# A change to a kernel

A Trainium2 kernel in Tile. Each change is traced through the code before it is run; then its result is given, and at the end why.

## The inputs

From the reference program:

~~~python
D_MODEL = 1024
BATCH = 1
SEQ = 512
DEPTH = 1
HEAD_DIM = 64
BLOCK = 128
N_META = 16
META_PAD = BLOCK - N_META
WINDOW = 128
ROPE_THETA = 10000.0
RMS_EPS = 1e-6
NEG_INF = -1e30
SWA_Q_HEADS = 16
SWA_KV_HEADS = 4
SWA_GROUP = SWA_Q_HEADS // SWA_KV_HEADS
SWA_WIDTH = SWA_Q_HEADS * HEAD_DIM
DIFF_HEADS = 8
DIFF_V_DIM = 2 * HEAD_DIM
DIFF_WIDTH = DIFF_HEADS * DIFF_V_DIM
D_FF = ((8 * D_MODEL // 3 + 255) // 256) * 256
QA_COLS = SWA_Q_HEADS * HEAD_DIM
KA_COLS = SWA_KV_HEADS * HEAD_DIM
VA_COLS = SWA_KV_HEADS * HEAD_DIM
QB_COLS = DIFF_HEADS * 2 * HEAD_DIM
KB_COLS = DIFF_HEADS * 2 * HEAD_DIM
VB_COLS = DIFF_WIDTH
GATE_COLS = 2 * D_MODEL
IN_COLS = QA_COLS + KA_COLS + VA_COLS + QB_COLS + KB_COLS + VB_COLS + GATE_COLS
kernel_name = "hybrid_swa_sink_diffattn_gated_encoder"
_drawn_inputs = setup_inputs
def setup_inputs(seed: int = 0) -> dict:
    key = jax.random.key(seed)
    ks = jax.random.split(key, 20)
    f32 = jnp.float32
    def nrm(k, shape, scale):
        return jax.random.normal(k, shape, f32) * scale
    def gain(k, shape):
        return 1.0 + 0.02 * jax.random.normal(k, shape, f32)
    return {
        "x": nrm(ks[0], (BATCH, SEQ, D_MODEL), 1.0),
        "meta_tokens": nrm(ks[1], (N_META, D_MODEL), 1.0),
        "pre_mix_gain": gain(ks[2], (DEPTH, D_MODEL)),
        "w_in": nrm(ks[3], (DEPTH, D_MODEL, IN_COLS), D_MODEL ** -0.5),
        "b_gate": nrm(ks[4], (DEPTH, GATE_COLS), 0.1),
        "attn_sink": nrm(ks[5], (DEPTH, SWA_Q_HEADS), 0.5),
        "lambda_q1": nrm(ks[6], (DEPTH, HEAD_DIM), 0.1),
        "lambda_k1": nrm(ks[7], (DEPTH, HEAD_DIM), 0.1),
        "lambda_q2": nrm(ks[8], (DEPTH, HEAD_DIM), 0.1),
        "lambda_k2": nrm(ks[9], (DEPTH, HEAD_DIM), 0.1),
        "diff_subln_gain": gain(ks[10], (DEPTH, DIFF_V_DIM)),
        "w_branch_swa": nrm(ks[11], (DEPTH, SWA_WIDTH, D_MODEL), SWA_WIDTH ** -0.5),
        "w_branch_diff": nrm(ks[12], (DEPTH, DIFF_WIDTH, D_MODEL), DIFF_WIDTH ** -0.5),
        "w_out": nrm(ks[13], (DEPTH, D_MODEL, D_MODEL), D_MODEL ** -0.5),
        "post_mix_gain": gain(ks[14], (DEPTH, D_MODEL)),
        "pre_ffn_gain": gain(ks[15], (DEPTH, D_MODEL)),
        "w_ffn_in": nrm(ks[16], (DEPTH, D_MODEL, 2 * D_FF), D_MODEL ** -0.5),
        "w_ffn_out": nrm(ks[17], (DEPTH, D_FF, D_MODEL), D_FF ** -0.5),
        "post_ffn_gain": gain(ks[18], (DEPTH, D_MODEL)),
    }
def setup_inputs(seed=0):
    import zlib
    import numpy as np
    out = dict(_drawn_inputs(seed))
    spreads = {}
    factors = {'attn_sink': 62.024,
     'lambda_k2': 8.0,
     'diff_subln_gain': 2.922,
     'post_mix_gain': 3.476,
     'pre_ffn_gain': 3.403,
     'post_ffn_gain': 17.949,
     'lambda_q1': 3.443}
    for name, (base, spread) in spreads.items():
        noise = np.random.default_rng([zlib.crc32(name.encode()), seed]).standard_normal(out[name].shape)
        drawn = base * np.exp(spread * noise) if base else spread * noise
        out[name] = __import__('jax').numpy.asarray(drawn.astype(out[name].dtype))
    for name, factor in factors.items():
        out[name] = (out[name] * factor).astype(out[name].dtype)
    return out
~~~

## The kernel

This version passes the check below. Parts that the changes do not touch are left out, as marked.

~~~python
from contextlib import ExitStack
import numpy as np
import concourse.bass as bass
import concourse.tile as tile
from concourse import mybir
F32 = mybir.dt.float32
F32R = mybir.dt.float32r
BF16 = mybir.dt.bfloat16
AF = mybir.ActivationFunctionType
ALU = mybir.AluOpType
AX = mybir.AxisListType
PSUM = bass.MemoryType.PSUM
P = 128
D = 1024
KT = D // P
NTOK = 512
NMETA = 16
EXT = NTOK + NMETA
HALF = EXT // 2
KX = EXT + NMETA
DFF = 2816
NFF = DFF // P
LAMBDA_INIT = 0.8 - 0.6 * 1.0
EPS = 1e-6
class Order:
    def __init__(self):
        self.t = 0.0
        self.flags = {}
        self.pend = []
    def flag(self, name):
        self.flags[name] = self.t
    def after(self, *names, lat=0.0):
        f = self.flags
        return lambda: max([f[n] for n in names], default=0.0) + lat if all(n in f for n in names) else None
    def later(self, delay, cost, fn):
        self.pend.append((self.t + delay, cost, fn))
# ... lines 37 to 74 left out
    def __init__(self, tag=None, mk=None):
        self.tag, self.mk, self.tile, self.slot = tag, mk, None, None
        self.users, self.writers, self.left = [], [], 0
    @property
    def t(self):
        if self.tile is None:
            self.tile = self.mk()
        return self.tile
class Task:
    def __init__(self, n, eng, cost, fn, prio, port, land):
        self.n, self.eng, self.cost, self.fn, self.prio, self.port, self.land = n, eng, cost, fn, prio, port, land
        self.deps, self.alloc, self.bufs, self.done, self.start = set(), [], [], None, None
class Plan:
    SLACK = {-1: 0.0, 0: 0.0, 1: 0.4, 2: 1.5, 3: 2.0, 4: 3.0, 5: 6.0, 6: 8.0, 7: 15.0}
    AFTER = dict(PE=0.22, ACT=0.07, DVE=0.07, POOL=0.12, SP=0.1)
    def __init__(self, tags):
        self.slots = {t: [0.0] * n for t, n in tags.items()}
        self.tasks, self.sigs, self.bufs, self.last = [], {}, [], {}
    def buf(self, tag=None, mk=None):
        b = Buf(tag, mk)
        self.bufs.append(b)
        return b
    def held(self, tag, tile):
        b = self.buf(tag)
        b.tile = tile
        b.slot = self.slots[tag].index(0.0)
        self.slots[tag][b.slot] = None
        return b
    def ready(self, b, t):
        k = Task(-1, "SP", 0.0, None, 0, False, 0.0)
        k.start = k.done = t
        b.writers.append(k)
# ... lines 107 to 133 left out
    def run(self):
# ... lines 135 to 138 left out
        while any(todo.values()):
            best = None
            for e, ks in todo.items():
# ... lines 142 to 168 left out
                if best is None or t < best[0]:
                    best = (t, k)
            assert best is not None, "tasks wait for each other: %s" % [
                (k.n, k.eng, k.fn.__qualname__, [b.tag for b in k.alloc]) for ks in todo.values() for k in ks
                if all(d.done is not None for d in k.deps)]
# ... lines 174 to 192 left out
def encoder(ctx, tc, I, out, dbg=None):
# ... lines 194 to 196 left out
    def dump(name, ap):
        if name in dbg:
            sp.dma_start(out=dbg[name], in_=ap)
    const = ctx.enter_context(tc.tile_pool(name="const", bufs=1))
    wp = ctx.enter_context(tc.tile_pool(name="wp", bufs=3))
    big = ctx.enter_context(tc.tile_pool(name="big", bufs=1))
    def sub_hi(lo, src, hi, eng=None):
        (eng or dve).tensor_tensor(out=lo, in0=src, in1=hi.bitcast(F32), op=ALU.subtract)
    def split(hi, lo, src, scale=None, eng=None):
        if scale is None:
            act.copy(out=hi, in_=src)
            sub_hi(lo, src, hi, eng)
        else:
            act.activation(out=hi, in_=src, func=AF.Copy, scale=scale)
            dve.scalar_tensor_tensor(out=lo, in0=src, scalar=scale, in1=hi.bitcast(F32),
                                     op0=ALU.mult, op1=ALU.subtract)
    nw = [0]
    def load_w(src, k=KT, dst=None):
        raw = wp.tile([P, k, D // k], F32, tag="wr", name="wr", bufs=RB)
        sp.dma_start(out=raw, in_=src.rearrange("p (k c) -> p k c", k=k))
        if dst is None:
            dst = [wp.tile([P, k, D // k], F32R, tag=t, name=t) for t in ("wh", "wl")]
# ... lines 219 to 226 left out
    def mm_t(n):
        return max(0.109, n / 2400.0 + 0.0135)
    def mm3(ps, a, b, first, last, **more):
        ah, al = a
        bh, bl = b
        pe.matmul(out=ps, lhsT=ah, rhs=bh, start=first, stop=False, **more)
        pe.matmul(out=ps, lhsT=ah, rhs=bl, start=False, stop=False, **more)
        pe.matmul(out=ps, lhsT=al, rhs=bh, start=False, stop=last, **more)
    def proj_g(ps, w, x, c0, c1):
        for k in range(KT):
            mm3(ps, (w[0][:, k, :], w[1][:, k, :]), (x[0][:, k, c0:c1], x[1][:, k, c0:c1]),
                k == 0, k == KT - 1)
            yield 3 * mm_t(c1 - c0), 0.0
    def proj(*a):
        for _ in proj_g(*a):
            pass
    def rsqrt_cols(pl, ss, n, scale, tag, extra=None, bufs=1):
        m = ss.shape[1]
        v, h, y, z = (pl.tile([P, m], F32, tag=tag + c, name=tag + c, bufs=bufs) for c in "vhyz")
# ... lines 246 to 258 left out
    ident = const.tile([P, P], F32, name="ident")
    ones = const.tile([P, P], F32R, name="ones")
    vec = const.tile([P, 8 + 16 + 16 + 3], F32, name="vec")
    hb = const.tile([P, 16], F32, name="hb")
    nsink = const.tile([P, 16], F32, name="nsink")
    g08 = const.tile([P, 1], F32, name="g08")
    nlam = const.tile([P, 1], F32, name="nlam")
    qsc = const.tile([P, 1], F32, name="qsc")
    mhalf = const.tile([P, 8], F32, name="mhalf")
    epsc = const.tile([P, 1], F32, name="epsc")
    mgain = vec[:, 0:8]
    low, sign = vec[:, 41:42], vec[:, 42:43]
    zero = const.tile([P, 256], F32, name="zero")
    NB = 8
    LAT = dict(norm=8.32)
    RB = 3
    RT = 5
# ... lines 276 to 278 left out
    zp = ctx.enter_context(tc.tile_pool(name="zp", bufs=1))
    at = tc.tile_pool(name="at", bufs=1)
    atp = at.__enter__()
    rot = atp.tile([P, 3, EXT], F32, name="rot")
    rbc = atp.tile([P, EXT], F32, name="rbc")
    ps = ctx.enter_context(tc.tile_pool(name="ps", bufs=1, space=PSUM))
    swap = tc.tile_pool(name="sa", bufs=2, space=PSUM)
    sap = swap.__enter__()
    sd = []
    def s_one():
        return sap.tile([P, 512], F32, tag="Sw", name="Sw")
    def s_two(name):
        if not sd:
            swap.__exit__(None, None, None)
            sd.append(ctx.enter_context(tc.tile_pool(name="sd", bufs=1, space=PSUM)))
        return sd[0].tile([P, 2, 512], F32, tag="S", name=name)
    def pr_t(n=512):
        t = ps.tile([P, 512], F32, tag="pr", name="pr", bufs=3)
        return t[:, 0:n]
    def tr_t():
        return ps.tile([P, 512], F32, tag="tr", name="tr", bufs=2)
    start = tc.manual_schedule(engines={mybir.EngineType.DVE, mybir.EngineType.Activation, mybir.EngineType.SP})
    start.__enter__()
    warm = atp.tile([P, P], BF16, tag="rt", name="warm", bufs=RT)
    dve.memset(warm, 0.0)
    wps = ps.tile([P, 512], F32, tag="av", name="wps")
    for _ in range(60):
        pe.matmul(out=wps[:, 0:P], lhsT=warm, rhs=warm, start=True, stop=True)
    xh = big.tile([P, KT, EXT], F32R, tag="xh", name="xh")
    xl = big.tile([P, KT, EXT], F32R, tag="xl", name="xl")
    X = (xh, xl)
    xn = big.tile([P, 4, D], F32, tag="t1", name="xn")
    xm = big.tile([NMETA, D], F32, tag="oh", name="xm")
    sp.dma_start(out=vec, in_=I["vec"])
    xr = [zp.tile([P, 2, EXT], F32, tag="kk", name="xr", bufs=4) for _ in range(4)]
    def x_load(k):
        sp.dma_start(out=xr[k // 2][:, k % 2], in_=I["xT"][k])
    def x_split(k):
        r = xr[k // 2][:, k % 2]
        act.activation(out=xh[:, k, :], in_=r, func=AF.Copy, scale=mgain[:, k:k + 1])
        dve.scalar_tensor_tensor(out=xl[:, k, :], in0=r, scalar=mgain[:, k:k + 1],
                                 in1=xh[:, k, :].bitcast(F32), op0=ALU.mult, op1=ALU.subtract)
    def w_half(w, n, h):
        if h == 0:
            w.extend([wp.tile([P, KT, P], F32, tag="wr", name="wr", bufs=RB),
                      wp.tile([P, KT, P], F32R, tag="wh", name="wh"), wp.tile([P, KT, P], F32R, tag="wl", name="wl")])
        ks = slice(h * KT // 2, (h + 1) * KT // 2)
        sp.dma_start(out=w[0][:, ks], in_=I["w_in"][n].rearrange("p (k c) -> p k c", k=KT)[:, ks])
        split(w[1][:, ks], w[2][:, ks], w[0][:, ks])
# ... lines 328 to 339 left out
    wV = load_w(I["w_in"][2], dst=[atp.tile([P, KT, P], F32R, tag="p", name="wV", bufs=2) for _ in range(2)])
# ... lines 341 to 351 left out
    onesf = atp.tile([P, P], F32, tag="rt", name="onesf", bufs=RT)
# ... lines 353 to 366 left out
    ss = const.tile([P, 5], F32, name="ss")
    pool.memset(ss, 1.0)
    for t in range(5):
        src, n = (xn[:, t], P) if t < 4 else (xm, NMETA)
        jk = atp.tile([P, D], BF16, tag="rt", name="jk", bufs=RT)
# ... lines 372 to 376 left out
    kraw = [atp.tile([P, EXT], F32, tag="q", name="kraw", bufs=8) for _ in range(2)]
# ... lines 378 to 382 left out
    rps = ps.tile([P, 512], F32, tag="av", name="rps")
    for t in range(4):
        rb = atp.tile([P, P], F32, tag="rt", name="rb", bufs=RT)
        dve.tensor_copy(out=rb, in_=rst[:, t:t + 1].broadcast_to([P, P]))
        pe.transpose(out=rps[:, t * P:(t + 1) * P], in_=rb, identity=ident)
    rb = atp.tile([P, P], F32, tag="rt", name="rb", bufs=RT)
# ... lines 389 to 395 left out
    lt = atp.tile([P, 4, 64], F32, tag="rt", name="lt", bufs=RT)
    sp.dma_start(out=lt, in_=I["lam"])
    lj = atp.tile([P, 2, 64], F32, tag="rt", name="lj", bufs=RT)
    ls = const.tile([P, 2], F32, name="ls")
# ... lines 400 to 405 left out
    bd1 = atp.tile([P, 512], F32R, tag="rt", name="bdm", bufs=RT)
    for c in range(2):
        pool.tensor_copy(out=bd1[:, c * 256:(c + 1) * 256], in_=zero)
    mk1 = atp.tile([P, 416], F32, tag="rt", name="mk1", bufs=RT)
    mk2 = atp.tile([P, 400], F32, tag="rt", name="mk2", bufs=RT)
# ... lines 411 to 416 left out
    def sb(tag, shape, dt, name, n, pool_=None):
        return buf(tag, lambda: (pool_ or atp).tile(shape, dt, tag=tag, name=name, bufs=n))
    def bank(tag, n, name):
        return buf(tag, lambda: ps.tile([P, 512], F32, tag=tag, name=name, bufs=n))
# ... lines 421 to 434 left out
    def products(w, x, xb, c0, c1, dep=()):
        wh, wl = w
        pb = bank("pr", 3, "pr")
        for k in range(KT):
            T("PE", 3 * mm_t(c1 - c0),
              lambda k=k: mm3(pb.t[:, 0:c1 - c0], (wh.t[:, k, :], wl.t[:, k, :]),
                              (x[0][:, k, c0:c1], x[1][:, k, c0:c1]), k == 0, k == KT - 1),
              r=[wh, wl] + xb, w=[pb], dep=dep, prio=20 + nfill[0])
        return pb
    def rope_t(hl, pa, pb, c0, n, p0, o0, scale, more=False):
        ta = sb("ta", [P, 2, HALF], F32, "ta", 2)
        tb = sb("tb", [P, 2, HALF], F32, "tb", 1)
        m = 2 * n / 528.0
        def half(t, src, i):
            dve.tensor_tensor(out=t.t[:, :, 0:n], in0=src.t[:, p0:p0 + n].unsqueeze(1).broadcast_to([P, 2, n]),
                              in1=rot[:, i:i + 2, c0:c0 + n], op=ALU.mult)
        def low(o, n):
            dve.scalar_tensor_tensor(out=hl.t[:, :, 1, o:o + n], in0=ta.t[:, :, 0:n], scalar=scale,
                                     in1=hl.t[:, :, 0, o:o + n].bitcast(F32), op0=ALU.mult, op1=ALU.subtract)
        def high(o, n):
            act.activation(out=hl.t[:, :, 0, o:o + n], in_=ta.t[:, :, 0:n], func=AF.Copy, scale=scale)
# ... lines 456 to 460 left out
        parts = [(o0, n, m)] + [(EXT, NMETA, 0.06)] * more
# ... lines 462 to 465 left out
    def move(out, in_, r, w, dep=(), land=2.7):
        return T("SP", 0.6, lambda: sp.dma_start(out=out().bitcast(F32), in_=in_().bitcast(F32)), r=r, w=w, dep=dep,
                 prio=2, land=land)
    X_ = []
    w3 = [pl.held(t, x) for t, x in zip(("wh", "wl"), wV2)]
    def v_scaled(pv):
        vt = sb("vt", [P, EXT], F32, "VT", 1)
        for h in range(2):
            cs = slice(h * HALF, (h + 1) * HALF)
            T("DVE", 0.43, lambda h=h, cs=cs: dve.tensor_tensor(out=vt.t[:, cs], in0=pv[h].t[:, 0:HALF], in1=rbc[:, cs],
                                                               op=ALU.mult), r=[pv[h]], w=[vt], prio=4)
        return vt
# ... lines 478 to 488 left out
        def blocks():
            for b in range(4):
                pe.transpose(out=tr.t[:, b * P:(b + 1) * P], in_=vt.t[:, NMETA + b * P:NMETA + (b + 1) * P],
                             identity=ident)
        T("PE", 0.44, blocks, r=[vt], w=[tr], dep=dep, prio=8)
        return tr, tm
    def split_t(hi, lo, src, r, wh_, wl_, ca=0.59, cd=0.69, prio=1, chain=None):
        T("ACT", ca, lambda: act.copy(out=hi(), in_=src()), r=r, w=[wh_], prio=prio, chain=chain)
        T("DVE", cd, lambda: sub_hi(lo(), src(), hi()), r=r + [wh_], w=[wl_], prio=prio)
    VS, VM = [], []
# ... lines 499 to 507 left out
        T("DVE", 0.3, lambda: dve.scalar_tensor_tensor(out=m.t[:, :, 1, :], in0=msrc(), scalar=sign,
                                                       in1=m.t[:, :, 0, :].bitcast(F32), op0=ALU.mult, op1=ALU.subtract),
          r=[tm, m], w=[m], prio=2)
        VS.append(t)
        VM.append(m)
    oh = big.tile([P, KT, NTOK], F32R, tag="oh", name="oh")
    ol = big.tile([P, KT, NTOK], F32R, tag="ol", name="ol")
    OH = [buf() for _ in range(16)]
    Sw2 = [s_one(), s_one()]
    S0 = pl.held("S", Sw2)
    aTm = atp.tile([P, 512], F32R, tag="am", name="aTm")
    for c in range(2):
        act.copy(out=aTm[:, c * 256:(c + 1) * 256], in_=zero)
    AM = buf()
    BD = [AM, pl.held("rt", bd1)]
    MK = [pl.held("rt", t) for t in (mk1, mk2)]
    PV = [pl.held("tr", t) for t in pV]
    for b in MK:
        pl.ready(b, 5.0)
    ROT = buf()
    T("DVE", 1.84, lambda: dve.tensor_tensor(out=rot, in0=rot, in1=rbc.unsqueeze(1).broadcast_to([P, 3, EXT]),
                                             op=ALU.mult), w=[ROT], prio=5)
    KB = []
    KR = [buf(None, lambda t=t: t) for t in kraw]
    hk = sb("hl", [P, 2, 2, KX], F32R, "hl", 1, zp)
    for s in range(2):
        rope_t(hk, KR[0], KR[1], s * HALF, HALF, s * HALF, s * HALF, 1.0, more=(s == 0))
    for g in range(4):
        K = sb("kk", [P, 2, KX], F32R, "KK", 4, zp)
# ... lines 537 to 540 left out
    BLK = [
# ... lines 542 to 546 left out
    QS, PT, HH = {}, {}, {}
    Ssteps, Ttr = {}, {}
    def small(shape, name):
        b = buf(None, lambda: atp.tile([P] + shape, F32, tag=name, name=name, bufs=4))
        return b
# ... lines 552 to 556 left out
        hl = sb("hl", [P, 2, 2, KX], F32R, "hl", 1, zp)
# ... lines 558 to 566 left out
    def s_swa(u):
# ... lines 568 to 572 left out
        ph = [buf() for _ in range(4)]
# ... lines 574 to 578 left out
        for hh in range(4):
            h = 4 * g + hh
            S = buf("Sh")
            def prod(hh=hh, S=S):
                for x in range(2):
                    pe.matmul(out=Sw2[S.slot][:, 0:nk], lhsT=QS[g][hh].t[:, i * P:(i + 1) * P],
                              rhs=KB[g].t[:, x, r0:r1], start=(x == 0), stop=(x == 1))
            Ssteps[u].append(T("PE", 0.08 + 2 * mm_t(nk), prod, r=[QS[g][hh], KB[g]], w=[S], keep=[S0], prio=1))
            T("DVE", 0.21 + 0.5 * c, lambda hh=hh, S=S, h=h: dve.tensor_tensor_reduce(
                out=pt.t[:, hh, 0:nk], in0=Sw2[S.slot][:, 0:nk], in1=mask, scale=1.0, scalar=nsink[:, h:h + 1],
                op0=ALU.add, op1=ALU.min, accum_out=nm.t[:, hh:hh + 1]),
              r=[S, MK[0], MK[1]], w=[ph[hh]], keep=[pt, S0], prio=0)
# ... lines 591 to 601 left out
    def t_swa(u):
        g, i = divmod(u, 4)
        blocks = BLK[i][2]
        pt, ph = PT[u], HH[u]
        O = bank("av", 1, "O")
# ... lines 607 to 620 left out
                T("DVE", 0.24, lambda rs=rs, cs=cs: dve.scalar_tensor_tensor(
                    out=bd[rs, cs], in0=tm.t[rs, 0:P], scalar=low[rs], in1=w.t[rs].bitcast(F32), op0=ALU.mult,
                    op1=ALU.subtract), r=[tm, w], w=[D_], prio=1)
# ... lines 624 to 626 left out
            def trans(o=o, tr=tr):
                for hh in range(4):
                    pe.transpose(out=tr.t[:, hh * P:(hh + 1) * P], in_=pt.t[:, hh, o:o + P], identity=ident)
# ... lines 630 to 647 left out
            T("DVE", 0.42, lambda r=r, rs=rs: dve.tensor_tensor(out=ot.t[rs, 1], in0=Ov()[0:64, :, r, :], in1=ot.t[rs, 0],
                                                                op=ALU.add), r=[O, tb_[r]], w=[ot], prio=-1)
# ... lines 650 to 652 left out
    T1 = [buf() for _ in range(KT)]
    t1 = big.tile([P, KT, NTOK], F32, tag="t1", name="t1")
    tanhs = []
    def gate(j):
        pg = products(weights(I["w_in"][36 + j]), X, X_, NMETA, EXT)
        T("DVE", 0.69, lambda: dve.tensor_tensor(out=t1[:, j, :], in0=pg.t, in1=rbc[:, NMETA:EXT], op=ALU.mult),
          r=[pg], w=[T1[j]], prio=4)
        tanhs.append(T("ACT", 0.73, lambda: act.activation(out=t1[:, j, :], in_=t1[:, j, :], func=AF.Tanh, scale=0.5,
                                                           bias=hb[:, j:j + 1]), w=[T1[j]], prio=7))
    heads = {}
    def qk(h):
        hd = heads.setdefault(h, {})
        early = heads[h - 2]["S"][2:3] if h >= 2 else Ssteps[6 + 7 * h][-1:]
        late = heads[h - 2]["S"][3:4] if h >= 2 else Ssteps[7 + 7 * h][-1:]
        wa, wb = weights(I["w_in"][12 + 3 * h], early), weights(I["w_in"][13 + 3 * h], early)
        hl = sb("hl", [P, 2, 2, KX], F32R, "hl", 1, zp)
# ... lines 669 to 673 left out
        for c in range(2):
            K = sb("kk", [P, 2, EXT], F32R, "Kd", 4, zp)
            Q = sb("q", [P, EXT], F32R, "Qd", 8)
# ... lines 677 to 687 left out
    def vd(h):
        hd = heads.setdefault(h, {})
        early = heads[h - 2]["Av"][0:1] if h >= 2 else Ssteps[6 + 8 * h][-1:]
# ... lines 691 to 694 left out
        V = sb("v", [P, 2, 4, P], F32R, "Vd", 2)
# ... lines 696 to 700 left out
        T("DVE", 0.22, lambda: dve.tensor_copy(out=m.t[64:80], in_=m.t[0:16]), r=[m], w=[m], prio=2)
        hd["V"], hd["m"] = V, m
    def s_diff(h):
        hd = heads[h]
        Q, K = hd["Q"], hd["K"]
# ... lines 706 to 708 left out
        A = [buf() for _ in range(4)]
        nm, den, rc = (small([2, 4], n) for n in ("nm", "den", "rc"))
        hd["S"] = []
        for c in range(2):
            for i in range(4):
                S = buf("S", lambda: s_two("Sd"))
                def prod(c=c, i=i, S=S):
                    for s in range(2):
                        for x in range(2):
                            pe.matmul(out=S.t[:, s, 0:HALF], lhsT=Q[c].t[:, i * P:(i + 1) * P],
                                      rhs=K[c].t[:, x, s * HALF:(s + 1) * HALF], start=(x == 0), stop=(x == 1))
# ... lines 720 to 722 left out
                T("DVE", 0.71, lambda S=S, c=c, one=one: dve.tensor_reduce(
                    out=nm.t[:, c, one], in_=S.t[:, :, 0:HALF], axis=AX.XY, op=ALU.min), r=[S], w=[], sig=("n", h, c, i),
                  prio=0)
# ... lines 726 to 735 left out
                    T("DVE", 0.16, lambda one=one: dve.tensor_tensor(out=rc.t[:, 1, one], in0=rc.t[:, 1, one], in1=nlam,
                                                                    op=ALU.mult), on=[("r", h, c, i)],
                      sig=("m", h, i), prio=0, port=True)
                    T("DVE", 0.77, lambda p=p, i=i, one=one: dve.scalar_tensor_tensor(
                        out=a[i](), in0=p(), scalar=rc.t[:, 1, one], in1=a[i](), op0=ALU.mult, op1=ALU.add),
                      r=pw, w=[A[i]], keep=[pp[0] if i == 3 else pa], on=[("m", h, i)], prio=0, port=True)
        hd["a"], hd["A"], hd["keep"] = a, A, [pa, pp[0]]
    lnx, dd, results, B1 = [], [], [], []
    def t_diff(h):
        hd = heads[h]
        a, A, V, m = hd["a"], hd["A"], hd["V"], hd["m"]
        O = bank("av", 1, "Od")
# ... lines 748 to 752 left out
            def trans(o=o, kk=kk, tr=tr):
                for i in range(4):
                    pe.transpose(out=tr.t[0:kk, i * P:(i + 1) * P], in_=a[i]()[:, o:o + kk], identity=ident)
# ... lines 756 to 764 left out
            def high(kb=kb, ah=ah):
                for x in range(2):
                    pe.matmul(out=O.t, lhsT=V.t[:, x, kb], rhs=ah.t, start=(kb == 0 and x == 0), stop=False)
# ... lines 768 to 777 left out
        def sums():
            pe.matmul(out=mp.t, lhsT=ones, rhs=sh.t, start=True, stop=False)
            pe.matmul(out=mp.t, lhsT=ones, rhs=sl.t, start=False, stop=True)
# ... lines 781 to 789 left out
        T("DVE", 0.69, lambda: dve.scalar_tensor_tensor(out=z.t, in0=z.t, scalar=-0.5, in1=v.t, op0=ALU.mult, op1=ALU.mult),
          r=[v], w=[z], prio=5, port=True)
        T("DVE", 0.69, lambda: dve.scalar_tensor_tensor(out=y.t, in0=z.t, scalar=1.5, in1=y.t, op0=ALU.add, op1=ALU.mult),
          r=[z], w=[y], prio=5, port=True)
        T("DVE", 0.75, lambda: dve.scalar_tensor_tensor(out=ob.t, in0=ob.t, scalar=g08, in1=y.t, op0=ALU.mult, op1=ALU.mult),
          r=[y], w=[ob], prio=5, port=True)
        def hi():
            if not dd:
                dd.append(big.tile([P, KT, NTOK], F32R, tag="oh", name="dh"))
                dd.append(big.tile([P, KT, NTOK], F32R, tag="ol", name="dl"))
            act.copy(out=dd[0][:, h, :], in_=ob.t)
        D_ = buf()
# ... lines 802 to 804 left out
    def behind(ins, before):
        for b in before:
            tc.add_manual_dep(ins.ins, b.ins.name,
                              mybir.DependencyInfo(mybir.DependencyClass.NoSync, mybir.DependencyReason.DATA),
                              reason="table set")
    def b1(j):
        pb = products(weights(I["w_bs"][j], Ttr[14][-1:]), (oh, ol), OH, 0, NTOK)
        B1.append(T("DVE", 0.69, lambda: dve.scalar_tensor_tensor(out=t1[:, j, :], in0=t1[:, j, :], scalar=1.0, in1=pb.t,
                                                                  op0=ALU.add, op1=ALU.mult),
                    r=[pb], w=[T1[j]], prio=4))
    def gate2(js, tag, n, early, dep):
        z = sb(tag, [P, len(js), NTOK], F32, "z2", n, zp)
        for x, j in enumerate(js):
            pg = products(weights(I["w_in"][44 + j], early), X, X_, NMETA, EXT, dep)
            def ev(x=x, j=j, pg=pg):
                z2[j] = z.t[:, x, :]
                dve.tensor_tensor(out=z2[j], in0=pg.t, in1=rbc[:, NMETA:EXT], op=ALU.mult)
            T("DVE", 0.69, ev, r=[pg], w=[], keep=[z], prio=4)
    v_swa(PV)
    v_swa([products(w3, X, X_, h * HALF, (h + 1) * HALF) for h in range(2)])
# ... lines 825 to 828 left out
    for u in range(16):
        s_swa(u)
        t_swa(u)
        if u in (1, 5):
            q_swa(2 + u // 4)
        for j in {0: (2,), 1: (3,), 2: (4,), 8: (5,)}.get(u, ()):
            gate(j)
    for c in range(2):
# ... lines 837 to 861 left out
    gate2((6, 7), "kk", 4, S6[3:4], S6[5:6])
    gate2((0, 1, 2, 3), "hl", 1, S6[7:8], [heads[7]["moved"]])
    with tc.manual_schedule(engines={mybir.EngineType.DVE, mybir.EngineType.Activation, mybir.EngineType.SP,
                                     mybir.EngineType.Pool}):
        pl.run()
    dh, dl = dd
# ... lines 868 to 870 left out
    mh = big.tile([P, KT, NTOK], F32R, tag="xh", name="mh")
    ml = big.tile([P, KT, NTOK], F32R, tag="xl", name="ml")
    at.__exit__(None, None, None)
    tl = ctx.enter_context(tc.tile_pool(name="tl", bufs=1))
    def bd_products(b, ks):
        for k in ks:
            mm3(b[1], (b[0][0][:, k, :], b[0][1][:, k, :]), (dh[:, k, :], dl[:, k, :]), k == 0, k == KT - 1)
    first = [(load_w(I["w_bd"][j]), pr_t()) for j in range(2)]
    for b in first:
        bd_products(b, range(KT - 1))
    for j in range(KT):
        b = first[j] if j < 2 else (load_w(I["w_bd"][j]), pr_t())
        bd_products(b, range(KT - 1 if j < 2 else 0, KT))
        pb = b[1]
        dve.scalar_tensor_tensor(out=z2[j], in0=z2[j], scalar=1.0, in1=pb, op0=ALU.add, op1=ALU.mult)
        dve.tensor_tensor(out=t1[:, j, :], in0=t1[:, j, :], in1=z2[j], op=ALU.add)
        split(mh[:, j, :], ml[:, j, :], t1[:, j, :], scale=0.5)
    dump("mh", mh.bitcast(F32))
    nb = {"acc": 0, "wk": 0}
    def acc_t():
        n = nb["acc"] % 4
        nb["acc"] += 1
        if n < 2:
            return tr_t()
        if n == 2:
            nb["S"] = s_two("acc")
        return nb["S"][:, n - 2]
    def wk_t():
        nb["wk"] += 1
        return pr_t() if nb["wk"] % 4 else ps.tile([P, 512], F32, tag="av", name="wk")
    gb = [zp.tile([P, D], F32, tag="kk", name="gb", bufs=4) for n in range(2)]
    xrow = zp.tile([P, 2, D], F32, tag="hl", name="xrow")
    h2 = big.tile([P, 4, D], F32, tag="t1", name="h2")
    uh = big.tile([P, KT, NTOK], F32R, tag="oh", name="uh")
    ul = big.tile([P, KT, NTOK], F32R, tag="ol", name="ul")
    U = (uh, ul)
    def two(tag, n, name):
        return tl.tile([P, 2, 512], F32R, tag=tag, name=name, bufs=n)
    woh = tl.tile([P, 16, 512], F32R, tag="T", name="woh").rearrange("p (k s) c -> p k s c", s=2)
# ... lines 910 to 912 left out
    def wout(k):
        if k == 0:
            wts[0] = load_w(I["w_out"][0], k=2)
            return
        raw = wp.tile([P, 2, 512], F32, tag="wr", name="wr", bufs=RB)
        sp.dma_start(out=raw, in_=I["w_out"][k].rearrange("p (k c) -> p k c", k=2))
        wts[k] = woh[:, k - 1], wol[k - 1]
        split(*wts[k], raw)
    accs = {}
    def out_step(t, k, first, last):
        ts = slice(t * P, (t + 1) * P)
        for s in range(2):
            mm3(accs[t][s], (mh[:, k, ts], ml[:, k, ts]), (wts[k][0][:, s], wts[k][1][:, s]), first, last)
    mid = Order()
    for k in range(KT):
# ... lines 928 to 948 left out
    def m_norm():
        for t in range(4):
# ... lines 951 to 957 left out
            sq2 = tl.tile([P, 2], F32, tag="sq2", name="sq2", bufs=2)
            for s in range(2):
                jk = tl.tile([P, D], BF16, tag="up", name="jk2", bufs=2)
                act.activation(out=jk[:, 0:512], in_=acc[s], func=AF.Square, accum_out=sq2[:, s:s + 1])
            dve.tensor_tensor(out=sq2[:, 0:1], in0=sq2[:, 0:1], in1=sq2[:, 1:2], op=ALU.add)
            r = rsqrt_cols(tl, sq2[:, 0:1], P, 1.0 / D, "r1", bufs=2)
            for s in range(2):
                cs = slice(s * 512, (s + 1) * 512)
                dve.scalar_tensor_tensor(out=h2[:, t, cs], in0=acc[s], scalar=r, in1=gb[0][:, cs],
                                         op0=ALU.mult, op1=ALU.mult)
                dve.tensor_tensor(out=h2[:, t, cs], in0=h2[:, t, cs], in1=xn[:, cs], op=ALU.add)
            s3 = tl.tile([P, 1], F32, tag="s3", name="s3", bufs=2)
            jk = tl.tile([P, D], BF16, tag="up", name="jk3", bufs=2)
# ... lines 971 to 975 left out
            for s in range(2):
# ... lines 977 to 980 left out
                trv = tr.rearrange("p (k t) -> p k t", k=4)
                ts = slice(t * P, (t + 1) * P)
                split(uh[:, 4 * s:4 * s + 4, ts], ul[:, 4 * s:4 * s + 4, ts], trv)
                if not uT:
                    uT.extend(zp.tile([P, 4, 256], F32, tag="kk", name="uT", bufs=4) for _ in range(2))
                if t == 2 and s == 0:
                    x = big.tile([P, KT, 256], F32, tag="xl", name="uT")
# ... lines 988 to 991 left out
    NSPLIT = 3
    NPLAIN = 5
    hf = {}
    def hid(j):
        x = j // KT if j < 2 * KT else 2 + (j - 2 * KT) // 2
        if x not in hf:
            hf[x] = (big.tile([P, KT, NTOK], F32, tag=("xh", "xl")[x], name="hid") if x < 2 else
                     tl.tile([P, 2, 512], F32, tag="hr", name="hid", bufs=3))
        return hf[x][:, j - KT * x if x < 2 else j % 2, :]
    def ffn_in(j, c0, c1):
        n = c1 - c0
        wg = load_w(I["w_fi"][j])
        wu = load_w(I["w_fi"][NFF + j])
        pg, pu = (x[:, 0:n] for x in ((tr_t(), tr_t()) if j == NPLAIN - 1 else (wk_t(), wk_t())))
        yield from proj_g(pg, wg, U, c0, c1)
        yield from proj_g(pu, wu, U, c0, c1)
        sg = tl.tile([P, NTOK], F32, tag="sg", name="sg", bufs=2)[:, 0:n]
        act.activation(out=sg, in_=pg, func=AF.Silu)
        dve.tensor_tensor(out=hid(j)[:, c0:c1], in0=sg, in1=pu, op=ALU.mult)
    mid.run([m_norm(), m_out()])
    TM = tl.tile([P, 4, 2, 4, 256], F32R, tag="T", name="TM")
    B11, B21, B12, B22 = uT
    def combine(i, x, y, op):
        t = tl.tile([P, 4, 256], F32, tag="sx", name="tf", bufs=4)
        dve.tensor_tensor(out=t, in0=x, in1=y, op=op)
        split(TM[:, i, 0], TM[:, i, 1], t)
        return t
    t1_ = combine(0, B12, B11, ALU.subtract)
    t2_ = combine(1, B22, t1_, ALU.subtract)
    combine(2, B22, B12, ALU.subtract)
    combine(3, B21, t2_, ALU.subtract)
    def u_part(k, c):
        return [x[:, 4 * k:4 * k + 4, 256 * c:256 * c + 256] for x in U]
    RHS = [u_part(0, 0), u_part(1, 0), u_part(1, 1), *((TM[:, i, 0], TM[:, i, 1]) for i in (3, 0, 1, 2))]
    nx = [0]
    def pair():
        nx[0] += 1
        return zp.tile([P, 2, 512], F32R, tag="kk", name="sx", bufs=4) if nx[0] % 2 else two("sx", 4, "sx")
    def prep(j):
        g = wp.tile([P, KT, P], F32, tag="wr", name="wg", bufs=RB)
        u = wp.tile([P, KT, P], F32, tag=("wh", "wl")[j % 2], name="wu")
# ... lines 1033 to 1036 left out
        gh, gl = (wp.tile([P, D], F32R, tag=t, name=t) for t in ("wh", "wl"))
        act.copy(out=gh, in_=g)
        S = zp.tile([P, 4, 512], F32, tag="hl", name="S")
        g1, g2, u1, u2 = g[:, 0:512], g[:, 512:], u[:, 0:512], u[:, 512:]
        dve.tensor_tensor(out=S[:, 0], in0=u1, in1=u2, op=ALU.add)
        dve.tensor_tensor(out=S[:, 1], in0=S[:, 0], in1=g1, op=ALU.subtract)
        sub_hi(gl, g, gh)
        dve.tensor_tensor(out=S[:, 2], in0=g1, in1=u1, op=ALU.subtract)
        dve.tensor_tensor(out=S[:, 3], in0=g2, in1=S[:, 1], op=ALU.subtract)
        ha, la, uu, hb_, lb = (pair() for _ in range(5))
        split(ha, la, S[:, 0:2])
        split(uu[:, 0], uu[:, 1], u2)
        split(hb_, lb, S[:, 2:4])
        return [(gh[:, 0:512], gl[:, 0:512]), (gh[:, 512:], gl[:, 512:]), (hb_[:, 1], lb[:, 1]), (uu[:, 0], uu[:, 1]),
                (ha[:, 0], la[:, 0]), (ha[:, 1], la[:, 1]), (hb_[:, 0], lb[:, 0])]
    def product(o, n, lhs, first=True):
        lhs, rhs = [x.rearrange("p (k c) -> p k c", k=4) for x in lhs[n - 1]], RHS[n - 1]
        for k in range(4):
            mm3(o, (lhs[0][:, k], lhs[1][:, k]), (rhs[0][:, k], rhs[1][:, k]), first and k == 0, k == 3,
                skip_group_check=not first)
    def finish(j, w, X_, ZW, s12, up):
        product(ZW[:, 256:512], 3, w, first=False)
        sg = tl.tile([P, NTOK], F32, tag="sg", name="sg", bufs=2)
        dve.tensor_tensor(out=sg, in0=ZW, in1=s12, op=ALU.add)
        act.activation(out=sg, in_=sg, func=AF.Silu)
        dve.tensor_tensor(out=hid(j), in0=sg, in1=up, op=ALU.mult)
    NC = NFF // 2
    NH = 4
    PLAIN = range(2 * NH, NC)
    tags = iter(("wr", "wh", "wl") * 40)
    def slot(dt=F32R):
        t = next(tags)
        return wp.tile([P, 2, 512], dt, tag=t, name="f" + t, bufs=RB)
    def w_fo(dst, s, c):
        sp.dma_start(out=dst, in_=I["w_fo"][s * NC + c].rearrange("p (k c) -> p k c", k=2))
    def streamed(s, c):
        raw = slot(F32)
        w_fo(raw, s, c)
        return raw
    hq = []
    quad = {}
    def quadrants():
        b = tl.tile([P, 16, 512], F32, tag="T", name="b21")
        quad[21], quad[12] = b[:, 0:KT], b[:, KT:]
        quad[11] = big.tile([P, KT, 512], F32, tag="oh", name="b11")
        quad[22] = big.tile([P, KT, 512], F32, tag="ol", name="b22")
        for q in ((21,), (12, 11), (22,)):
            for c in range(NH):
                for x in q:
                    w_fo(quad[x][:, 2 * c:2 * c + 2], x % 10 - 1, (x // 10 - 1) * NH + c)
    sets, aset, Ssum = {}, {}, []
    def a_split(ph, h, src):
        tag = ("sx", "kk")[h]
        hi, lo = ((tl if tag == "sx" else zp).tile([P, 4, 256], F32R, tag=tag, name="fa", bufs=4) for _ in range(2))
        split(hi, lo, src)
        aset[ph, h] = hi, lo
    def b_split(ph, c, src):
        hi, lo = slot(), slot()
        split(hi, lo, src)
        sets[ph, c] = hi, lo
    def f_prep(ph, c):
        h, first = c // 2, c % 2 == 0
        ks, bs = slice(4 * h, 4 * h + 4), slice(2 * c, 2 * c + 2)
        a11, a21, a12, a22 = (hq[x][:, ks, y * 256:(y + 1) * 256] for x in range(2) for y in range(2))
        def tt(out, x, y, op):
            dve.tensor_tensor(out=out, in0=x, in1=y, op=op)
        if ph in (5, 6, 4) and first:
            t1_, b12, b21, b22 = (quad[x][:, ks] for x in (11, 12, 21, 22))
            if ph == 5:
                tt(t1_, b12, t1_, ALU.subtract)
            elif ph == 6:
                tt(t1_, b22, t1_, ALU.subtract)
            else:
                tt(b21, b21, t1_, ALU.subtract)
        if first:
            if ph == 5:
                if not Ssum:
                    Ssum.append(zp.tile([P, KT, 256], F32, tag="hl", name="fS"))
                tt(Ssum[0][:, ks], a21, a22, ALU.add)
            elif ph == 6:
                tt(Ssum[0][:, ks], Ssum[0][:, ks], a11, ALU.subtract)
            elif ph == 3:
                tt(a12, a12, Ssum[0][:, ks], ALU.subtract)
            elif ph == 7:
                tt(a21, a11, a21, ALU.subtract)
        b = {1: None, 2: 21, 5: 11, 6: 11, 3: 22, 7: 12, 4: 21}[ph]
        b_split(ph, c, quad[b][:, bs] if b else streamed(0, c))
        if first:
            a_split(ph, h, {1: a11, 2: a12, 3: a12, 4: a22, 7: a21}.get(ph) if ph not in (5, 6) else Ssum[0][:, ks])
        if ph == 3 and c == NH - 1:
            for x in range(2):
                y = slice(4 * x, 4 * x + 4)
                tt(quad[12][:, y], quad[22][:, y], quad[12][:, y], ALU.subtract)
    def f_step(o, ph, c, start):
        (ah, al), (bh, bl) = aset[ph, c // 2], sets[ph, c]
        for t in range(2):
            for k in range(2):
                x, ts = 2 * (c % 2) + k, slice(t * P, (t + 1) * P)
                mm3(o[t], (ah[:, x, ts], al[:, x, ts]), (bh[:, k], bl[:, k]), start and c == 0 and k == 0,
                    c == NH - 1 and k == 1, skip_group_check=True)
    prev = None
    w = prep(NPLAIN)
    for j in range(NPLAIN, NFF):
        nw_ = prep(j + 1) if j + 1 < NFF else None
        X2, ZW = wk_t()[:, 0:256], wk_t()
        s12 = tl.tile([P, 512], F32, tag="s12", name="s12", bufs=2)
        up = tl.tile([P, 512], F32, tag="up", name="up", bufs=2)
        u3 = tl.tile([P, 256], F32, tag="u3", name="u3", bufs=2)
# ... lines 1145 to 1147 left out
        if prev:
            product(prev[2], 4, prev[1], first=False)
            act.copy(out=prev[5][:, 0:256], in_=prev[2])
        product(X2, 6, w, first=False)
        act.copy(out=s12[:, 256:512], in_=X2)
        product(ZW[:, 256:512], 5, w)
        if prev:
            finish(*prev)
        if nw_ is None:
            hq.extend(hf[x] for x in range(2))
            for c in range(2):
                f_prep(1, c)
        product(X2, 7, w, first=False)
        act.copy(out=u3, in_=X2)
        dve.tensor_tensor(out=up[:, 256:512], in0=ZW[:, 256:512], in1=u3, op=ALU.add)
        prev = (j, w, X2, ZW, s12, up)
        w = nw_
    FX = [wk_t(), wk_t()]
    f_prep(1, 2)
    f_step(FX, 1, 0, True)
    product(prev[2], 4, prev[1], first=False)
    act.copy(out=prev[5][:, 0:256], in_=prev[2])
    f_step(FX, 1, 1, True)
    finish(*prev)
    quadrants()
    gb2 = [tl.tile([P, 512], F32, tag="s12", name="gb2", bufs=2) for _ in range(2)]
    for s in range(2):
        sp.dma_start(out=gb2[s], in_=I["gains"][:, 2, s * 512:(s + 1) * 512])
    fo = tl.tile([P, 2, 4], F32, name="fo")
    FZ = s_two("FZ")
    FZ = [FZ[:, 0], FZ[:, 1]]
    FW3, FW5 = [tr_t(), tr_t()], [wk_t(), wk_t()]
    snap, ph_, wps_ = {}, {}, {}
    def hid_split(c):
        if 0 not in ph_:
            x = big.tile([P, KT, 512], F32R, tag="ol", name="ph")
            y = zp.tile([P, 4, 512], F32R, tag="hl", name="ph")
            for n, z in enumerate((x[:, 0:4], x[:, 4:8], y)):
                ph_[n] = z[:, 0:2], z[:, 2:4]
        hi, lo = ph_[c - PLAIN[0]]
        split(hi, lo, hf[2 + c - PLAIN[0]])
    def p_prep(s, c):
        raw = streamed(s, c)
        hi, lo = slot(), slot()
        split(hi, lo, raw)
        wps_[s, c] = hi, lo
        if s == 1:
            hid_split(c)
    def p_step(o, t, s, c, last):
        hi, lo = ph_[c - PLAIN[0]]
        w, ts = wps_[s, c], slice(t * P, (t + 1) * P)
        for k in range(2):
            mm3(o, (hi[:, k, ts], lo[:, k, ts]), (w[0][:, k], w[1][:, k]), False, last and k == 1,
                skip_group_check=True)
    def snapshot(n, src, tag):
        snap[n] = [tl.tile([P, 512], F32, tag=tag, name="snap", bufs=2) for _ in range(2)]
        for t in range(2):
            act.copy(out=snap[n][t], in_=src[t])
    def square(t, s, src):
        jk = tl.tile([P, 512], BF16, tag="u3", name="jk4", bufs=2)
        act.activation(out=jk, in_=src, func=AF.Square, accum_out=fo[:, s, t:t + 1])
    f = []
    def early(t, src, add):
        if not f:
            f.append(big.tile([P, 4, D], F32, tag="xh", name="f"))
        y = f[0][:, t, 512:]
        dve.tensor_tensor(out=y, in0=src, in1=add, op=ALU.add)
        square(t, 0, y)
        dve.tensor_tensor(out=y, in0=y, in1=gb2[1], op=ALU.mult)
        dve.tensor_scalar(out=fo[:, 0, t:t + 1], in0=fo[:, 0, t:t + 1], scalar1=1.0 / D, scalar2=EPS,
                          op0=ALU.mult, op1=ALU.add)
    steps = [(ph, c) for ph in (1, 2, 5, 6, 3) for c in range(NH)] + [("s1", c) for c in PLAIN] + \
        [(ph, c) for ph in (7, 4) for c in range(NH)] + [("s0", c) for c in PLAIN]
    ready = [3]
    def prep_to(n):
        while ready[0] < min(n, len(steps)):
            ph, c = steps[ready[0]]
            f_prep(ph, c) if isinstance(ph, int) else p_prep(int(ph[1]), c)
            ready[0] += 1
    dest = {1: FX, 2: FZ, 5: FW5, 6: FX, 3: FW3, 7: FX, 4: FX}
    for i, (ph, c) in enumerate(steps):
        if i < 2:
            continue
        prep_to(i + (2 if i < 4 or not isinstance(ph, int) else 3))
        if ph == "s0":
            continue
        if ph == "s1":
            for t in range(4):
                p_step((FW3 + FW5)[t], t, 1, c, c == PLAIN[-1])
            if c == PLAIN[-1]:
                for t in range(2):
                    early(t, FW3[t], snap[5][t])
            continue
        f_step(dest[ph], ph, c, ph in (1, 5))
        if c == NH - 1:
            if ph in (1, 6):
                for t in range(2):
                    act.copy(out=(FZ if ph == 1 else FW3)[t], in_=FX[t])
            elif ph in (5, 7):
                snapshot(ph, FW5 if ph == 5 else FX, "sg" if ph == 5 else "up")
            if ph == 7:
                for t in range(2, 4):
                    early(t, FW5[t - 2], snap[7][t - 2])
    f = f[0]
    for t in range(4):
        o = (FZ + FX)[t]
        for c in PLAIN:
            p_step(o, t, 0, c, c == PLAIN[-1])
        square(t, 1, o)
        r = rsqrt_cols(tl, fo[:, 1, t:t + 1], P, 1.0 / D, "r3", extra=fo[:, 0, t:t + 1], bufs=2)
        dve.tensor_tensor(out=f[:, t, 0:512], in0=o, in1=gb2[0], op=ALU.mult)
        for x in range(2):
            cx = slice(x * 512, (x + 1) * 512)
            dve.scalar_tensor_tensor(out=f[:, t, cx], in0=f[:, t, cx], scalar=r, in1=h2[:, t, cx],
                                     op0=ALU.mult, op1=ALU.add)
            sp.dma_start(out=out[t * P:(t + 1) * P, cx], in_=f[:, t, cx])
    manual.__exit__(None, None, None)
def _tiles(w, cols):
    w = w[:, cols].reshape(KT, P, -1, P)
    return np.ascontiguousarray(w.transpose(2, 1, 0, 3)).reshape(-1, P, D)
# ... lines 1268 to 1281 left out
def prepare(**a):
# ... lines 1283 to 1306 left out
    cs, sn = (np.tile(fn(ang), (4, 1)).astype(np.float32) for fn in (np.cos, np.sin))
# ... lines 1308 to 1310 left out
    big = np.float32(1e30)
    L = np.where(k >= q, 0, big).astype(np.float32)
    R = np.where(k <= q, 0, big).astype(np.float32)
    Z = lambda n: np.zeros((P, n), np.float32)
# ... lines 1315 to 1317 left out
def build(nc, arrays, tile_mod, dbg_shapes=()):
    I = {}
    for n, v in arrays.items():
        I[n] = nc.dram_tensor(f"in_{n}_dram", v.shape, mybir.dt.from_np(v.dtype), kind="ExternalInput").ap()
    out = nc.dram_tensor("out_0_dram", (NTOK, D), F32, kind="ExternalOutput").ap()
    dbg = {n: nc.dram_tensor(f"dbg_{n}", s, F32, kind="ExternalOutput").ap() for n, s in dbg_shapes}
    with tile_mod.TileContext(nc, schedule_with_timeline_sim=True) as tc:
        with ExitStack() as ctx:
            encoder(ctx, tc, I, out, dbg)
def kernel(**inputs):
    import concourse.bacc as _bacc
    import concourse.tile as _tile
    from concourse.bass_utils import run_bass_kernel_spmd as _run
    d = prepare(**inputs)
    nc = _bacc.Bacc("TRN2", target_bir_lowering=False, num_devices=1, dynamic_dma_scratch_size=1024)
    build(nc, d, _tile)
    r = _run(nc, [{f"in_{n}_dram": v for n, v in d.items()}], core_ids=[0])
    return r.results[0]["out_0_dram"].reshape(1, NTOK, D)
~~~

## The check

Each version is built for the chip and then run in the instruction-level simulator with its race detector on. The run must end, and the outputs must be finite and agree with the reference within bounds. A version can fail by a data race, a semaphore race, a deadlock, NaN or inf, wrong values, a read of memory that it has not written, or a refusal by the build. The simulator fills memory that was never written with NaN and refuses most reads of bytes that still belong to an earlier tile. Tile gives a tile its slot at its first write; tiles of one tag take their slots in the order in which the code first writes them, while other ready work may be reordered; a deadlock over slots is found when the kernel is built. The race detector takes semaphore waits and drains, with what follows from them, as order. Queue order serves between TensorE's matmuls and transposes, except in the row-tile case below; on another engine it does not order a compute instruction's write after an earlier compute instruction's read, whatever the distance. It also counts as data races, when nothing orders them, two engines on one PSUM bank and 32-partition quadrant, reads included; two matmuls from different row tiles of one tiling mode into one bank and quadrant; and two Pool instructions in which different Q7 cores both read or both write the same 16 partitions, the cores being counted from each operand's start partition. A wait on an engine's compute instruction covers its earlier compute instructions. Most reads of SBUF or PSUM bytes last written under another tensor's name are refused, padding included.

## Change 1, to the kernel above

~~~diff
--- before.py
+++ after.py
@@ -1085,6 +1085,9 @@
                 for x in q:
                     w_fo(quad[x][:, 2 * c:2 * c + 2], x % 10 - 1, (x // 10 - 1) * NH + c)
     sets, aset, Ssum = {}, {}, []
+    BEHIND = {(2, 0): [("S1", 0), ("S1", 1)], (2, 2): [("T1", 0)], (2, 3): [("T1", 1)],
+              (5, 1): [("T2", 0), ("S2", 0)], (5, 3): [("T2", 1), ("S2", 1)], (6, 1): [("S4", 0)], (6, 2): [("S4", 1)],
+              (3, 1): [("T3", 0)], (3, 2): [("T3", 1)], (7, 1): [("T4", 0)], (7, 3): [("T4", 1)]}
     def a_split(ph, h, src):
         tag = ("sx", "kk")[h]
         hi, lo = ((tl if tag == "sx" else zp).tile([P, 4, 256], F32R, tag=tag, name="fa", bufs=4) for _ in range(2))
@@ -1094,39 +1097,29 @@
         hi, lo = slot(), slot()
         split(hi, lo, src)
         sets[ph, c] = hi, lo
+    def parts(h):
+        ks = slice(4 * h, 4 * h + 4)
+        return [hq[x][:, ks, y * 256:(y + 1) * 256] for x in range(2) for y in range(2)]
+    def add(what, h):
+        ks = slice(4 * h, 4 * h + 4)
+        a11, a21, a12, a22 = parts(h)
+        t, b12, b21, b22 = (quad[x][:, ks] for x in (11, 12, 21, 22))
+        if not Ssum:
+            Ssum.append(zp.tile([P, KT, 256], F32, tag="hl", name="fS"))
+        S = Ssum[0][:, ks]
+        o, x, y = dict(S1=(S, a21, a22), S2=(S, S, a11), S3=(a21, a11, a21), S4=(a12, a12, S),
+                       T1=(t, b12, t), T2=(t, b22, t), T3=(b12, b22, b12), T4=(b21, b21, t))[what]
+        dve.tensor_tensor(out=o, in0=x, in1=y, op=ALU.add if what == "S1" else ALU.subtract)
     def f_prep(ph, c):
-        h, first = c // 2, c % 2 == 0
-        ks, bs = slice(4 * h, 4 * h + 4), slice(2 * c, 2 * c + 2)
-        a11, a21, a12, a22 = (hq[x][:, ks, y * 256:(y + 1) * 256] for x in range(2) for y in range(2))
-        def tt(out, x, y, op):
-            dve.tensor_tensor(out=out, in0=x, in1=y, op=op)
-        if ph in (5, 6, 4) and first:
-            t1_, b12, b21, b22 = (quad[x][:, ks] for x in (11, 12, 21, 22))
-            if ph == 5:
-                tt(t1_, b12, t1_, ALU.subtract)
-            elif ph == 6:
-                tt(t1_, b22, t1_, ALU.subtract)
-            else:
-                tt(b21, b21, t1_, ALU.subtract)
-        if first:
-            if ph == 5:
-                if not Ssum:
-                    Ssum.append(zp.tile([P, KT, 256], F32, tag="hl", name="fS"))
-                tt(Ssum[0][:, ks], a21, a22, ALU.add)
-            elif ph == 6:
-                tt(Ssum[0][:, ks], Ssum[0][:, ks], a11, ALU.subtract)
-            elif ph == 3:
-                tt(a12, a12, Ssum[0][:, ks], ALU.subtract)
-            elif ph == 7:
-                tt(a21, a11, a21, ALU.subtract)
+        h = c // 2
         b = {1: None, 2: 21, 5: 11, 6: 11, 3: 22, 7: 12, 4: 21}[ph]
-        b_split(ph, c, quad[b][:, bs] if b else streamed(0, c))
-        if first:
-            a_split(ph, h, {1: a11, 2: a12, 3: a12, 4: a22, 7: a21}.get(ph) if ph not in (5, 6) else Ssum[0][:, ks])
-        if ph == 3 and c == NH - 1:
-            for x in range(2):
-                y = slice(4 * x, 4 * x + 4)
-                tt(quad[12][:, y], quad[22][:, y], quad[12][:, y], ALU.subtract)
+        b_split(ph, c, quad[b][:, 2 * c:2 * c + 2] if b else streamed(0, c))
+        if c % 2 == 0:
+            a11, a21, a12, a22 = parts(h)
+            a_split(ph, h, {1: a11, 2: a12, 3: a12, 4: a22, 7: a21}.get(ph) if ph not in (5, 6) else
+                    Ssum[0][:, 4 * h:4 * h + 4])
+        for what in BEHIND.get((ph, c), ()):
+            add(*what)
     def f_step(o, ph, c, start):
         (ah, al), (bh, bl) = aset[ph, c // 2], sets[ph, c]
         for t in range(2):
@@ -1164,11 +1157,14 @@
         w = nw_
     FX = [wk_t(), wk_t()]
     f_prep(1, 2)
+    start = tc.manual_schedule(engines={mybir.EngineType.DVE, mybir.EngineType.Activation, mybir.EngineType.SP})
+    start.__enter__()
     f_step(FX, 1, 0, True)
     product(prev[2], 4, prev[1], first=False)
     act.copy(out=prev[5][:, 0:256], in_=prev[2])
     f_step(FX, 1, 1, True)
     finish(*prev)
+    f_prep(1, 3)
     quadrants()
     gb2 = [tl.tile([P, 512], F32, tag="s12", name="gb2", bufs=2) for _ in range(2)]
     for s in range(2):
@@ -1193,6 +1189,8 @@
         wps_[s, c] = hi, lo
         if s == 1:
             hid_split(c)
+            if c > PLAIN[0]:
+                add("S3", c - PLAIN[0] - 1)
     def p_step(o, t, s, c, last):
         hi, lo = ph_[c - PLAIN[0]]
         w, ts = wps_[s, c], slice(t * P, (t + 1) * P)
@@ -1218,7 +1216,7 @@
                           op0=ALU.mult, op1=ALU.add)
     steps = [(ph, c) for ph in (1, 2, 5, 6, 3) for c in range(NH)] + [("s1", c) for c in PLAIN] + \
         [(ph, c) for ph in (7, 4) for c in range(NH)] + [("s0", c) for c in PLAIN]
-    ready = [3]
+    ready = [4]
     def prep_to(n):
         while ready[0] < min(n, len(steps)):
             ph, c = steps[ready[0]]
@@ -1234,11 +1232,10 @@
         if ph == "s1":
             for t in range(4):
                 p_step((FW3 + FW5)[t], t, 1, c, c == PLAIN[-1])
-            if c == PLAIN[-1]:
-                for t in range(2):
-                    early(t, FW3[t], snap[5][t])
             continue
         f_step(dest[ph], ph, c, ph in (1, 5))
+        if ph == 7 and c < 2:
+            early(c, FW3[c], snap[5][c])
         if c == NH - 1:
             if ph in (1, 6):
                 for t in range(2):
@@ -1261,6 +1258,7 @@
             dve.scalar_tensor_tensor(out=f[:, t, cx], in0=f[:, t, cx], scalar=r, in1=h2[:, t, cx],
                                      op0=ALU.mult, op1=ALU.add)
             sp.dma_start(out=out[t * P:(t + 1) * P, cx], in_=f[:, t, cx])
+    start.__exit__(None, None, None)
     manual.__exit__(None, None, None)
 def _tiles(w, cols):
     w = w[:, cols].reshape(KT, P, -1, P)
~~~

### Trace

1. Hunks in order.
 - `BEHIND`: a table from (phase, chunk) to operand combinations.
 - `f_prep` loses its in-place sums; `add` and `parts` hold them. They touch `hq` (tags `xh`/`xl`), `quad` (`T`, `oh`, `ol`) and `Ssum` (`hl`).
 - `start = tc.manual_schedule(...)` is entered after `f_prep(1, 2)`, fixing DVE, Activation and SP to code order. `f_prep(1, 3)` moves ahead of `quadrants()`.
 - `p_prep` gains `add("S3", c - PLAIN[0] - 1)` for s = 1.
 - `ready` goes from 3 to 4.
 - `early(t, FW3[t], snap[5][t])` moves from the last s1 step to phase 7, c = 0 and 1.
 - `start.__exit__` comes before `manual.__exit__`.

2. Step numbering. `steps` has phases 1, 2, 5, 6, 3 at 0 to 19, s1 at 20 to 22, phase 7 at 23 to 26, phase 4 at 27 to 30 and s0 at 31 to 33. With `ready = [4]`, (1,3) is already prepared. At i=2 `prep_to(4)` does nothing; i=3 prepares 4; i=4 prepares 5 and 6; after that index n is prepared at i=n-2. At i=18 and 19 come 20 and 21; i=20 none; i=21 gives 22; i=22 gives 23; i=23 gives 24 and 25. Nothing is prepared twice or skipped.

3. Do the A sums keep their values? S1 for both halves runs after (2,0), reads a21 and a22, and makes `Ssum`; (5,0) and (5,2) split it. S2 for h0 runs at (5,1), after the split at (5,0); for h1 at (5,3), after (5,2). Phase 6 splits it at (6,0) and (6,2). S4 for h0 at (6,1) reads the finished S2 and overwrites a12, whose plain value was last split at (2,0). S4 for h1 at (6,2) comes after that call's own `a_split`, and a12 h1 was last split at (2,2). Phase 3 reads them at (3,0) and (3,2). The order inside `f_prep` settles it: the `BEHIND` loop is its last statement.

4. S3: PLAIN is range(8, 11), so c=9 gives h=0 and c=10 gives h=1, at indices 21 and 22. It writes a21 = a11 - a21. a21's earlier reader is S1. Phase 7 splits a21 at indices 23 and 25, both later. a11 is never overwritten before that. The guard `if s == 1` keeps s0 from repeating it.

5. B sums. T1 for h0 at (2,2) and h1 at (2,3) makes b12 - b11 in `quad[11]`; phase 5 splits follow. T2 for h0 at (5,1) comes after `b_split` of chunks 0 and 1, which are exactly ks 0:4; T2 for h1 at (5,3) follows chunks 2 and 3. Phase 6 reads T2. T3 at (3,1) and (3,2) overwrites b12, already used by T1, and only reads b22. T4 at (7,1) and (7,3) makes b21 - T2, where b21 was last split in phase 2, and (4,0) is index 27. All quadrants are loaded by `quadrants()`, called before (2,0). Signs match the removed lines: only S1 adds. The values agree.

6. Does code order on three engines make a slot cycle? First the `wr`/`wh`/`wl` ring of nine. Phase 1 takes 12 slots, raw/hi/lo each. (1,3) takes 9 to 11 and reuses 0 to 2, set (1,0); `f_step(FX, 1, 0, True)` is written before the moved `f_prep(1, 3)`. (2,0) takes 12 and 13, reusing raw(1,1) and hi(1,1), whose product is also earlier. (2,2) takes 16 and 17, reusing hi/lo of (1,2), used at i=2, prepared at i=4. Closed.

7. Later in the ring. Index 20 takes 44 to 46 at i=18, reusing 35 to 37 (indices 15 and 16, both past). Index 21 takes 47 to 49 at i=19, reusing 38 to 40 (indices 17 and 18, past). Index 22 reuses 41 to 43 at i=21. Indices 24 and 25 at i=23 take 55 to 58, reusing 46 to 49 of the first two s1 sets, past. Index 32 takes 72 to 74 at i=30, reusing 63 to 65, whose last owner is index 29, past. Index 33 at i=32 reuses 66 to 68, past. Every reader is written before the reuse.

8. `sx` and `kk`: each phase takes two of the four in each. At (1,2), `fa` takes two `kk`. `nx` for j=21 runs 81 to 85, so uu (83) and lb (85) still hold two for products 4 and 3, while ha (81) is finished by products 5 and 6. Two plus two fit. (2,0) takes two `sx` while `fa` of (1,0) holds two; la and hb_ of j=21 have finished, since product 3 is in `finish`. Later phases reuse the pair from two phases back.

9. `hl`: `fS` is now first written at (2,0). The earlier owner, `S` of the last `prep`, is read only inside that `prep`. The next owner is `y` in `hid_split`, made at index 20; the last `fS` access is S4 h1 at index 14. `ol`: `x` is written at index 20 and needs `quad[22]` free; its last readers are T3 at index 18 and `b_split` at index 19, both earlier. Later `add` calls slice `quad[22]` and `Ssum` for all eight entries, but only the chosen entry reaches `dve.tensor_tensor`. Slicing issues no access.

10. `xh`: could `f` be written before the last read of `hq[0]`? At i=23, `prep_to(26)` runs first and includes index 25, whose `a_split(7, 1, a21)` is the last read of `hq[0]`. Only then does `early(0, ...)` write `f`. Under the old position, at i=22, the split at index 25 would have come later in code, which fixed DVE order would not allow; the move avoids that.

11. Do the moved `early` operands survive? FW3 gets its last product at index 22, and nothing writes its `tr` banks afterwards. Phase 7 writes FX, other banks. `snap[5]` is in tag `sg`, whose later tiles do not exist. `early(2..3)` still uses FW5 and `snap[7]`. In `early`, the parameter `add` hides the function only there. DVE and Activation meet on `fo` through tracked accesses.

12. SP in order: the (1,3) stream, then quadrants waiting for `T`, `oh`, `ol`, whose readers end in `finish(*prev)`, written earlier. `gb2` waits for both `s12`, likewise read there. PE's order and the PSUM flags do not change; `f_step` still opens with `ph in (1, 5)`. `rsqrt_cols` is partly left out, so its inner tiles are not judged; its caller consumes `r` before the next t.

13. Legality and ordering: the sums are fp32 SBUF `tensor_tensor` on DVE, all but S1 (which writes `Ssum` from a21 and a22) in place with identical patterns, so the partial-overlap hazard of two-port mode on the Trainium skill's VectorE page does not arise, and that page gives `tensor_tensor` no two-port mode anyway. Same-engine read-after-write needs a wait according to the same page; these are pool tiles, whose dependencies are tracked automatically.

14. Weighing: no fault was found. The riskiest new access is the first write of `f` into `xh` under fixed DVE order; `prep_to(i + 3)` at i=23, ahead of `early`, closes it. The remaining doubt is a slot wait in left-out lines. The forecast is a pass.

Verdict before the run: it passes the check (chance of passing: 86 in 100).

### Result

The version passed the check.

## Why change 1 passed

A near version deadlocked:

~~~text
DeadlockException: Deadlock detected!
Tile f_9892 (needed by I-9893, InstTensorTensor from kernel.py::1212) is waiting for a slot of tag 'xh' of pool 'big' (bufs=1); all of that tag's slots are held by hid_6790.
If the tiles on a line above must be live at the same time, raise bufs= for their tag or give some of them another tag.
  line 1332, in kernel: build(nc, d, _tile)
  line 1323, in build: with tile_mod.TileContext(nc, schedule_with_timeline_sim=True) as tc:
~~~

From that version to this one:

~~~diff
--- before.py
+++ after.py
@@ -1233,9 +1233,8 @@
             for t in range(4):
                 p_step((FW3 + FW5)[t], t, 1, c, c == PLAIN[-1])
-            if c == PLAIN[-1]:
-                for t in range(2):
-                    early(t, FW3[t], snap[5][t])
             continue
         f_step(dest[ph], ph, c, ph in (1, 5))
+        if ph == 7 and c < 2:
+            early(c, FW3[c], snap[5][c])
         if c == NH - 1:
             if ph in (1, 6):
~~~

The tightest place is the single `xh` slot. `hq[0]` is a `hid` tile under tag `xh`, and `f` takes that tag at its first write, in `early`. The last read of `hq[0]` is `a_split(7, 1, a21)`, made by step index 25, (7, 2).

At i=22 `prep_to(24)` reaches only index 23. At i=23 `prep_to(26)` makes indices 24 and 25 before the code comes to `if ph == 7 and c < 2:`, so the last split stands ahead of `f` on Activation and DVE, whose order `start` fixes.

The near version called `early` at the end of i=22. There the add into `f` precedes in DVE order the split that would free `hid`: the add waits for the slot and the split waits behind the add. The message names exactly this: an `InstTensorTensor` needing `f_9892`, tag `xh`, held by `hid_6790`. That the waiting reader is the (7, 2) split follows from the code; the message does not name it.

The kernel before the change also called `early` at i=22; likely it built because this tail was not yet under `start`, so other ready work could go first.

The rule comes from the message and the stated slot behaviour: with one buffer, a tile's first write waits for the old tile's readers.

On a chip. No chip run of this version is shown, and a pass in the simulator leaves that open.

The trace in hindsight. The forecast was right, and for the right cause. Step 10 decided it: it found the `xh` handover, the split at index 25 and the reason the old place at i=22 would block, which the near version's message bears out. The recount agrees: index 23 at i=22, indices 24 and 25 at i=23, nine ring slots, and `nx` from 81 to 85 for j=21. Step 12 set aside `rsqrt_cols`, and step 14 kept a doubt about slot waits in left-out lines; the pass settles both for the build and the simulator.

To carry over. When a region of a Tile kernel is put under a fixed engine order, find for each single-buffer tag the old tile's last read, and check by hand-run prefetch indices that it stands in the code before the new tile's first write.
